# A change to a kernel

A Trainium2 kernel in raw Bass. Each change is traced through the code before it is run; then its result is given, and at the end why.

## The inputs

From the reference program:

~~~python
D_MODEL = 2048
BATCH = 1
SEQ = 256
DEPTH = 1
HEAD_DIM = 64
SWA_Q_HEADS = D_MODEL // (2 * HEAD_DIM)
SWA_KV_HEADS = max(1, SWA_Q_HEADS // 8)
SWA_GROUP = SWA_Q_HEADS // SWA_KV_HEADS
SWA_WINDOW = 128
SWA_BLOCK = 128
MOBA_HEADS = D_MODEL // (2 * HEAD_DIM)
MOBA_BLOCK = 256
MOBA_TOPK = 3
MOBA_Q_CHUNK = 32
N_HEADS = SWA_Q_HEADS + MOBA_HEADS
D_SWA = SWA_Q_HEADS * HEAD_DIM
D_SWA_KV = SWA_KV_HEADS * HEAD_DIM
D_MOBA = MOBA_HEADS * HEAD_DIM
D_MIX = D_SWA + D_MOBA
D_QKV = D_SWA + 2 * D_SWA_KV + 3 * D_MOBA
SPLIT_POINTS = [D_SWA, D_SWA + D_SWA_KV, D_SWA + 2 * D_SWA_KV,
                D_SWA + 2 * D_SWA_KV + D_MOBA, D_SWA + 2 * D_SWA_KV + 2 * D_MOBA]
REL_BUCKETS = 32
REL_MAX_DISTANCE = 2048
N_GROUPS = 4
EXPERTS_PER_GROUP = 8
N_EXPERTS = N_GROUPS * EXPERTS_PER_GROUP
D_EXPERT = 512
EXPERT_TOPK = 2
EPS = 1e-6
NEG = -1e30
SCALE = 1.0 / math.sqrt(HEAD_DIM)
kernel_name = 'hybrid_swa_sink_moba_hmoe_adaln'
_drawn_inputs = setup_inputs
def setup_inputs(seed: int = 0) -> dict:
    key = jax.random.key(seed)
    ks = jax.random.split(key, 20)
    def nrm(k, shape, scale):
        return jax.random.normal(k, shape, jnp.float32) * scale
    d = D_MODEL
    return {
        'x': nrm(ks[0], (BATCH, SEQ, d), 1.0),
        'c': nrm(ks[1], (BATCH, d), 1.0),
        'rel_bias': nrm(ks[2], (REL_BUCKETS, N_HEADS), 0.5),
        'w_ada': nrm(ks[3], (DEPTH, d, 6 * d), 0.5 * d ** -0.5),
        'b_ada': nrm(ks[4], (DEPTH, 6 * d), 0.1),
        'norm1_g': 1.0 + nrm(ks[5], (DEPTH, d), 0.02),
        'norm2_g': 1.0 + nrm(ks[6], (DEPTH, d), 0.02),
        'w_qkv': nrm(ks[7], (DEPTH, d, D_QKV), d ** -0.5),
        'attn_sinks': nrm(ks[8], (DEPTH, SWA_Q_HEADS), 0.5),
        'swa_out_g': 1.0 + nrm(ks[9], (DEPTH, D_SWA), 0.02),
        'moba_out_g': 1.0 + nrm(ks[10], (DEPTH, D_MOBA), 0.02),
        'w_o': nrm(ks[11], (DEPTH, D_MIX, d), D_MIX ** -0.5),
        'w_group': nrm(ks[12], (DEPTH, d, N_GROUPS), d ** -0.5),
        'b_group': nrm(ks[13], (DEPTH, N_GROUPS), 0.01),
        'w_expert_router': nrm(ks[14], (DEPTH, d, N_EXPERTS), d ** -0.5),
        'b_expert_router': nrm(ks[15], (DEPTH, N_EXPERTS), 0.01),
        'w_gate': nrm(ks[16], (DEPTH, N_EXPERTS, d, D_EXPERT), d ** -0.5),
        'w_up': nrm(ks[17], (DEPTH, N_EXPERTS, d, D_EXPERT), d ** -0.5),
        'w_down': nrm(ks[18], (DEPTH, N_EXPERTS, D_EXPERT, d), D_EXPERT ** -0.5),
        'final_g': 1.0 + nrm(ks[19], (d,), 0.02),
    }
def setup_inputs(seed=0):
    import zlib
    import numpy as np
    out = dict(_drawn_inputs(seed))
    spreads = {}
    factors = {'norm1_g': 6.597,
     'norm2_g': 4.979,
     'attn_sinks': 8.0,
     'swa_out_g': 8.0,
     'moba_out_g': 8.0,
     'b_group': 8.0,
     'b_expert_router': 27.238,
     'final_g': 8.372}
    for name, (base, spread) in spreads.items():
        noise = np.random.default_rng([zlib.crc32(name.encode()), seed]).standard_normal(out[name].shape)
        drawn = base * np.exp(spread * noise) if base else spread * noise
        out[name] = __import__('jax').numpy.asarray(drawn.astype(out[name].dtype))
    for name, factor in factors.items():
        out[name] = (out[name] * factor).astype(out[name].dtype)
    return out
~~~

## The kernel

This version passes the check below. Parts that the changes do not touch are left out, as marked.

~~~python
import math
from contextlib import ExitStack
import numpy as np
import concourse.bass as bass
from concourse import mybir
F32 = mybir.dt.float32
I32 = mybir.dt.int32
ALU = mybir.AluOpType
ACT = mybir.ActivationFunctionType
AX = mybir.AxisListType
P = 128
D = 2048
T = 256
H = T // P
KT = D // P
HD = 64
NHA, NHB = 16, 16
NH = NHA + NHB
KVA = 2
# ... lines 20 to 22 left out
G, EPG = 4, 8
# ... lines 24 to 27 left out
EPS = 1e-6
NEG = -1e30
LOW = -3.0e38
SCALE = 1.0 / math.sqrt(HD)
# ... lines 32 to 39 stand in the diff
EXP_CHUNKS = 6
# ... lines 41 to 51 left out
GU_END = [k + 4 for k in GU_AT]
DN_END = [k + 2 for k in DN_AT]
C_ID, C_TRI, C_ONE = 0, P, 2 * P
# ... lines 55 to 61 left out
def constants():
# ... lines 63 to 74 left out
    bad = np.zeros((NH, UL), np.float32)
    bad[:NHA, (dist < 0) | (dist >= WINDOW)] = NEG
    bad[NHA:, dist < 0] = NEG
# ... lines 78 to 108 stand in the diff
    qkv_v = w_qkv[0].rearrange("(t p) n -> p t n", p=P)
    wo_v = w_o[0].rearrange("(t p) n -> p t n", p=P)
# ... lines 111 to 115 left out
    with ExitStack() as ctx:
        def sb(name, n, dt=F32):
            return ctx.enter_context(nc.sbuf_tensor(name, [P, n], dt))
        def sem(name):
            return ctx.enter_context(nc.semaphore(name))
        ring = sb("ring", RING * SLOT)
        r12 = sb("r12", 2 * H * D + SLOTS)
        r1, r2 = r12[:, 0:H * D], r12[:, H * D:2 * H * D]
# ... lines 124 to 134 stand in the diff
        def slot(s):
            return ring[:, s * SLOT:(s + 1) * SLOT]
        x0 = r1.rearrange("p (h n) -> p h n", h=H)
# ... lines 138 to 144 stand in the diff
        hTc = r12[:, 0:KT * PAIRS].rearrange("p (k n) -> p k n", n=PAIRS)
# ... lines 146 to 161 stand in the diff
        RT0 = o
        yd = W[:, 0:D]
        EQ = W[:, 2048:2560].rearrange("p (h n) -> p h n", h=H)
# ... lines 165 to 174 left out
        ident = cst[:, C_ID:C_ID + P]
        rev = cst[:, C_REV:C_REV + P]
        tri = cst[:, C_TRI:C_TRI + P]
        ones = cst[:, C_ONE:C_ONE + P]
        iota = cst[:, C_IOTA:C_IOTA + SLOTS]
# ... lines 180 to 191 stand in the diff
        esink = small(NHA * 2).rearrange("p (h t) -> p h t", t=2)
        part = small(H * WO_CHUNKS).rearrange("p (h c) -> p h c", h=H)
        posx, gatex = (small(H * (E + 4)).rearrange("p (h e) -> p h e", h=H) for _ in range(2))
# ... lines 195 to 209 left out
        R_gm, R_v1, R_v2, R_m, R_e2, R_w1 = (rt(H) for _ in range(6))
        R_mem, R_dst = rt(H, E), rt(H, E)
        R_d1, R_d2 = rt(H), rt(H)
# ... lines 213 to 224 stand in the diff
        aff_act, aff_dve = sem("aff_act"), sem("aff_dve")
        silu_e, silu_c = sem("silu_e"), sem("silu_c")
        accd, mod_ps, mod_ok, mod_out, mod_in = sem("accd"), sem("mod_ps"), sem("mod_ok"), sem("mod_out"), sem("mod_in")
        qkv_ok = sem("qkv_ok")
        s_ps, lg_ok, nm_ok, p_ok, sum_ok = sem("s_ps"), sem("lg_ok"), sem("nm_ok"), sem("p_ok"), sem("sum_ok")
# ... lines 230 to 232 left out
        x1_ok, x1_ss, xr_ok = sem("x1_ok"), sem("x1_ss"), sem("xr_ok")
# ... lines 234 to 242 left out
        cnt_ps, cnt_ok, base_ps, base_ok, gat_ok, win_ok, pairs_in, pad_ok, shift_ok = (
            sem("cnt_ps"), sem("cnt_ok"), sem("base_ps"), sem("base_ok"), sem("gat_ok"), sem("win_ok"),
            sem("pairs_in"), sem("pad_ok"), sem("shift_ok"))
        fg_in = sem("fg_in")
        fin_in, f_ss, f_ms, f_rt, f_r, o_ok, o_out = (sem("fin_in"), sem("f_ss"), sem("f_ms"), sem("f_rt"),
# ... lines 248 to 256 stand in the diff
                n[0] += 1
# ... lines 258 to 310 stand in the diff
                    t0 = (k // 2) * (KT // 2)
                    return (slot(s).rearrange("p (t n) -> p t n", n=FE), v[e, :, t0:t0 + KT // 2, :])
# ... lines 313 to 319 stand in the diff
                dst, src = expert_chunk(4 * (m // 24) + i, k, (S0 + m) % RING)
                sp.dma_start(dst, src).then_inc(landed[(S0 + m) % RING], 16)
            def final_gain():
                sp.dma_start(fgb, bass.AP(final_g.tensor, final_g.offset, [[0, P], [1, D]])).then_inc(fg_in, 16)
# ... lines 324 to 342 left out
            sp.wait_ge(o_out, 16 * 2 * H)
        @block.gpsimd
        def _(pool):
            pool.dma_start(line, line_d).then_inc(line_in, 16)
# ... lines 347 to 360 stand in the diff
                    pool.dma_start(wr[:, :, 0:G], w_group[0].rearrange("(p t) n -> p t n", t=KT)).then_inc(rw_in, 16)
                    pool.dma_start(wr[:, :, G:NR], w_router[0].rearrange("(p t) n -> p t n", t=KT)).then_inc(rw_in, 16)
# ... lines 363 to 369 stand in the diff
                if pt_ not in (G1, G2):
                    dst = {SH2: B2, SC2: A2}[pt_]
                    pool.dma_start(dst, m_scr[pt_].rearrange("(p t) -> p t", t=KT)).then_inc(mod_in, 16)
# ... lines 373 to 393 left out
        def _(act):
# ... lines 395 to 398 left out
            for h in range(H):
                if h:
                    act.wait_ge(ss_ok, h)
                A.activation(junk, x0[:, h, :], ACT.Square, accum_out=ssum[:, h:h + 1]).then_inc(ss_ok, 1)
            act.wait_ge(ms_ok, 1)
            A.activation(rstd, rstd, ACT.Sqrt).then_inc(rt_ok, 1)
            for i in range(0, KT // 2, 2):
# ... lines 406 to 442 stand in the diff
                             accum_out=psum_[:, h, 0:1])
                last = A.activation(L[:, h % 4, T:384], L[:, h % 4, T:384], ACT.Exp, bias=nmx[:, h, 1:2],
# ... lines 445 to 448 left out
            def pt_evac(h):
# ... lines 450 to 452 left out
                A.activation(PT[:, h % 4, :], PS[:, 2 + h % 2, 0:384], ACT.Copy).then_inc(pt_ok, 1)
            def squares(b):
                act.wait_ge(y_ok, b + 1)
# ... lines 456 to 462 stand in the diff
                    exps(h)
                if 2 <= h < NH + 2:
# ... lines 465 to 472 left out
            for cc in range(WO_CHUNKS):
                act.wait_ge(x1_ok, cc + 1)
                for h in range(H):
                    last = A.activation(sq[:, h * CW:(h + 1) * CW], x1[:, h, cc * CW:(cc + 1) * CW],
                                        ACT.Square, accum_out=part[:, h, cc:cc + 1])
                last.then_inc(x1_ss, 1)
                if cc < WO_CHUNKS - 1:
                    act.wait_ge(x1_ss, cc + 1)
            act.wait_ge(ms_ok, 2)
            A.activation(rstd, rstd, ACT.Sqrt).then_inc(rt_ok, 1)
            act.wait_ge(ab_ok, 2)
            for i in range(0, KT // 2, 2):
                act.wait_ge(tr_ps, KT // 2 + i + 1)
                for r in range(2):
                    t = 2 * i + r
                    last = A.activation(h2T[:, t, :], PS[:, i % 4, r * T:(r + 1) * T], ACT.Identity,
                                        scale=A2[:, t:t + 1], bias=B2[:, t:t + 1])
                last.then_inc(tr_act, 1)
# ... lines 491 to 542 left out
        def _(dve):
# ... lines 544 to 558 left out
            for h in range(H):
                V.tensor_scalar(idr[:, h * P:(h + 1) * P], ident, rstd[:, h:h + 1], None, ALU.mult).then_inc(id_ok, 1)
            for i in range(1, KT // 2, 2):
# ... lines 562 to 614 stand in the diff
                V.tensor_tensor_reduce(out=L[:, h % 4, T:384], in0=PS[:, h % 2, T:384], in1=B[:, P:T], scale=1.0,
                                       scalar=low, op0=ALU.add, op1=ALU.max, accum_out=nmx[:, h, 1:2]).then_inc(lg_ok, 1)
                dve.wait_ge(lg_ok, h + 1)
                V.tensor_scalar(nmx[:, h, :], nmx[:, h, :], -1.0, None, ALU.mult).then_inc(nm_ok, 1)
# ... lines 619 to 642 left out
            dve.wait_ge(y_ok, NH // 2)
            for b in range(KT):
                i = b // (KT // 2)
# ... lines 646 to 662 stand in the diff
            dve.wait_ge(rt_ok, 2)
            link(V.reciprocal(rstd, rstd))
            for h in range(H):
                V.tensor_scalar(idr[:, h * P:(h + 1) * P], ident, rstd[:, h:h + 1], None, ALU.mult).then_inc(id_ok, 1)
            dve.wait_ge(mod_in, 16 * 3)
            V.scalar_tensor_tensor(A2, A2, 1.0, g2T, ALU.add, ALU.mult).then_inc(ab_ok, 1)
            dve.wait_ge(ab_ok, 2)
            for i in range(1, KT // 2, 2):
                dve.wait_ge(tr_ps, KT // 2 + i + 1)
                for t in (2 * i, 2 * i + 1):
# ... lines 673 to 680 stand in the diff
            dve.wait_ge(rt_ps, 1)
            dve.wait_ge(mod_out, 16 * 4)
# ... lines 683 to 823 left out
        def _(pe):
# ... lines 825 to 827 left out
            def transposes(rows, done_act, done_dve):
                for i in range(KT // 2):
# ... lines 830 to 833 left out
                    for r in range(2):
                        for h in range(H):
                            last = mm(PS[:, i % 4, r * T + h * P:r * T + (h + 1) * P],
# ... lines 837 to 902 stand in the diff
# ... lines 903 to 917 left out
            def square_sums(b):
                pe.wait_ge(sq_ok, b + 1)
# ... lines 920 to 926 stand in the diff
                if 2 <= h < NH + 2:
# ... lines 928 to 932 left out
            for cc in range(WO_CHUNKS):
# ... lines 934 to 936 left out
                for h in range(H):
                    for t in range(KT):
                        if cc == 0 and h == 0:
# ... lines 940 to 946 stand in the diff
            pe.wait_ge(rw_in, 64)
            for t in range(KT):
                pe.wait_ge((tr_act, tr_dve)[t // 2 % 2], KT // 4 + t // 4 + 1)
# ... lines 950 to 974 left out
# ... lines 975 to 981 stand in the diff
# ... lines 982 to 1051 left out
def kernel(**inputs):
# ... lines 1053 to 1062 left out
    for name, a in arrays.items():
        args.append(nc.dram_tensor(name, a.shape, _mybir.dt.from_np(a.dtype), kind="ExternalInput").ap())
    shape = arrays["in_x"].shape
    args.append(nc.dram_tensor("out_0", shape, _mybir.dt.float32, kind="ExternalOutput").ap())
# ... lines 1067 to 1069 left out
~~~

## The check

Each version is built for the chip and then run in the instruction-level simulator with its race detector on. The run must end, and the outputs must be finite and agree with the reference within bounds. A version can fail by a data race, a semaphore race, a deadlock, NaN or inf, wrong values, a read of memory that it has not written, or a refusal by the build. The simulator fills memory that was never written with NaN and refuses most reads of bytes that still belong to an earlier tile. The race detector takes semaphore waits and drains, with what follows from them, as order. Queue order serves between TensorE's matmuls and transposes, except in the row-tile case below; on another engine it does not order a compute instruction's write after an earlier compute instruction's read, whatever the distance. It also counts as data races, when nothing orders them, two engines on one PSUM bank and 32-partition quadrant, reads included; two matmuls from different row tiles of one tiling mode into one bank and quadrant; and two Pool instructions in which different Q7 cores both read or both write the same 16 partitions, the cores being counted from each operand's start partition. A wait on an engine's compute instruction covers its earlier compute instructions. Most reads of SBUF or PSUM bytes last written under another tensor's name are refused, padding included.

## Change 1, to the kernel above

~~~diff
--- before.py
+++ after.py
@@ -32,8 +32,12 @@
 RING = 8
 SLOT = 4096
 CW = 256
-QKV_CHUNKS = (NHA * HD + 2 * KVA * HD + 3 * NHB * HD) // CW
+QT = 4
+QC = QT * P
+COLS = [0, (NHA + 2 * KVA) * HD, (NHA + 2 * KVA + NHB) * HD, (NHA + 2 * KVA + 2 * NHB) * HD]
+QKV_CHUNKS = QT * len(COLS) + 1
 WO_CHUNKS = D // CW
+WO_STEP = 4
 ADA_CHUNKS = KT // 2
 SH1, SC1, G1, SH2, SC2, G2 = range(6)
 UL = 384
@@ -78,31 +82,47 @@
     line[:, UL:] = bad
     return c, line
 def stream_plan():
-    order = [("ada", (part, j), "pe") for part in (SH1, SC1) for j in range(ADA_CHUNKS)]
-    vec = [("adv", (part, j), "dve") for part in (G1, SH2, SC2) for j in range(ADA_CHUNKS)]
-    done = 0
-    for c in range(QKV_CHUNKS):
-        order.append(("qkv", c, "pe"))
-        upto = min(len(vec), (c + 1) * len(vec) // (QKV_CHUNKS - 2))
-        order += vec[done:upto]
-        done = upto
-    order += [("bias", 0, "bias"), ("bias", 1, "bias"), ("x", 0, "x")]
+    order = []
+    place = {"a": 0, "w": 0}
+    def add(kind, i, who, half):
+        order.append((kind, i, who, (0 if half == "a" else 4) + place[half] % 4))
+        place[half] += 1
+    late = iter([(pt_, j) for pt_ in (G1, SH2, SC2, G2) for j in range(ADA_CHUNKS)])
+    for q in range(QT + 1):
+        if q <= 1:
+            for k in range(4):
+                add("ada", (q, k), "ada", "a")
+        if q < QT:
+            for k in range(4):
+                add("qkv", (q, k), "qkv", "w")
+                if 1 <= q and k < 3:
+                    add("adv", next(late), "adv", "a")
+        if 1 <= q < QT - 1:
+            for k in range(4):
+                add("ada", (q + 1, k), "ada", "a")
+    add("qkv", (QT, 0), "qkv", "w")
+    for _ in range(2 * ADA_CHUNKS - 9):
+        add("adv", next(late), "adv", "a")
+    add("bias", 0, "bias", "w")
+    add("bias", 1, "bias", "w")
+    add("x", 0, "x", "w")
     for c in range(WO_CHUNKS):
-        order += [("wo", c, "pe"), ("adv", (G2, c), "dve")]
-    number = {(k, i): n for n, (k, i, _) in enumerate(order)}
-    seen, free = {}, []
-    for _, _, who in order:
+        add("wo", c, "pe", "w")
+        add("adv", next(late), "adv", "a")
+        add("adv", next(late), "adv", "a")
+    number, held, seen, count = {}, {}, {}, [0] * RING
+    for kind, i, who, s in order:
         seen[who] = seen.get(who, 0) + 1
-        free.append((who, seen[who]))
-    return order, number, free
+        count[s] += 32 if kind == "ada" else 16
+        number[kind, i] = (s, len(held.setdefault(s, [])) + 1, count[s])
+        held[s].append((who, seen[who]))
+    return order, number, held, count
 def layer_kernel(nc, x, c, rel_bias, w_ada, b_ada, norm1_g, norm2_g, w_qkv, attn_sinks, swa_out_g,
                  moba_out_g, w_o, w_group, b_group, w_router, b_router, w_gate, w_up, w_down,
                  final_g, cst_d, line_d, out):
-    order, number, free_at = stream_plan()
-    N0 = len(order)
-    PE0 = sum(who == "pe" for _, _, who in order)
-    assert N0 % 2 == 0
-    S0 = N0 % RING
+    order, number, held, BEFORE = stream_plan()
+    PE0 = WO_STEP * WO_CHUNKS
+    S0 = 0
     x_v = x[0].rearrange("(h p) n -> p h n", p=P)
     out_v = out[0].rearrange("(h p) n -> p h n", p=P)
     ada_v = w_ada[0].rearrange("(p t) n -> p t n", t=KT)
@@ -124,11 +144,10 @@
         r3 = sb("r3", H * D)
         W = sb("W", 7424)
         cst = sb("cst", C_N)
-        vrow = sb("vrow", P)
         gysq = sb("gysq", H * CW + 2 * T)
         gy, sq = gysq[:, 0:H * CW], gysq[:, H * CW:H * CW + 2 * T]
         idr = sb("idr", H * P)
-        sm = sb("sm", 576)
+        sm = sb("sm", 608)
         ovi = sb("ovi", 1, I32)
         base_i = sb("base_i", ROUNDS * E, I32)
         PS = ctx.enter_context(nc.psum_tensor("PS", [P, 8, 512], F32))
@@ -138,7 +157,7 @@
         qT = r1.rearrange("p (b t) -> p b t", t=T)
         hT = r2.rearrange("p (k t) -> p k t", t=T)
         yT = hT
-        kTb = r3[:, :].rearrange("p (b t) -> p b t", t=T)
+        kTb = r3[:, 0:NHB // 2 * T].rearrange("p (b t) -> p b t", t=T)
         h2T = qT
         x1 = r3[:, :].rearrange("p (h n) -> p h n", h=H)
         acc = x1
@@ -146,16 +165,18 @@
         VW = (KVA + NHB) * HD
         v_sb = W[:, 0:H * VW].rearrange("p (h n) -> p h n", h=H)
         o = H * VW
-        kTa = W[:, o:o + 2 * KVA * T].rearrange("p (b t) -> p b t", t=T)
+        kTa = W[:, o:o + KVA * T].rearrange("p (b t) -> p b t", t=T)
         o += 2 * KVA * T
         L = W[:, o:o + 4 * 384].rearrange("p (b t) -> p b t", b=4)
         PT = W[:, o + 4 * 384:o + 8 * 384].rearrange("p (b t) -> p b t", b=4)
         ada_acc = W[:, o:o + D]
+        first_acc = W[:, 6400:6400 + 2 * QC]
         mrow = W[:, o + D:o + D + 512]
         brow = W[:, o + D + 512:o + D + 1024]
         line = W[0:NH, o:o + 2 * UL]
         relb = W[0:BUCKETS, o + 2 * UL:o + 2 * UL + NH]
         u_sb = W[0:NH, o + 2 * UL + NH:o + 3 * UL + NH]
+        vrow = W[:, 2816:2944]
         g1b = W[:, 0:D]
         wr = W[:, o - 4 * T:o - 4 * T + KT * NR].rearrange("p (t n) -> p t n", n=NR)
         lgT = W[0:NR, o - 4 * T + KT * NR:o - 4 * T + KT * NR + T]
@@ -180,12 +201,12 @@
         at = [0]
         def small(n):
             at[0] += n
-            assert at[0] <= 576
+            assert at[0] <= 608
             return sm[:, at[0] - n:at[0]]
         ssum, rstd = small(H), small(H)
         cT, cE = small(KT), small(KT)
-        g1T, goT, g2T = small(KT), small(KT), small(KT)
-        g1goT = sm[:, at[0] - 3 * KT:at[0] - KT]
+        g1T, goT, bshT, bscT, g2T = small(KT), small(KT), small(KT), small(KT), small(KT)
+        cols4 = sm[:, at[0] - 5 * KT:at[0] - KT]
         A1, B1, A2, B2 = small(KT), small(KT), small(KT), small(KT)
         sink = small(NHA)
         nmx, psum_, rden = (small(NH * 2).rearrange("p (h t) -> p h t", t=2) for _ in range(3))
@@ -213,12 +234,12 @@
         FG = (S0 + EXP_CHUNKS * E - RING) % RING
         fgb, sqr = slot(FG)[:, 0:D], r12[:, 0:512]
         x_in, cst_in, small_in, line_in = sem("x_in"), sem("cst_in"), sem("small_in"), sem("line_in")
-        c_in, brow1_in, vrow_in, vec_ps, mc_ps, mc_ok = (sem(n) for n in ("c_in", "brow1_in", "vrow_in", "vec_ps", "mc_ps", "mc_ok"))
+        c_in, vrow_in, vec_ps, mc_ps, mc_ok, first_ok, qb_ps = (
+            sem(n) for n in ("c_in", "vrow_in", "vec_ps", "mc_ps", "mc_ok", "first_ok", "qb_ps"))
         landed = [sem(f"landed{s}") for s in range(RING)]
         pe_chunk = sem("pe_chunk")
         ab_ok = sem("ab_ok")
         brow_in = sem("brow_in")
-        kz = sem("kz")
         u_ps, u_ok, u_out = sem("u_ps"), sem("u_ok"), sem("u_out")
         ss_ok, ms_ok, rt_ok, id_ok = sem("ss_ok"), sem("ms_ok"), sem("rt_ok"), sem("id_ok")
         tr_ps, tr_act, tr_dve = sem("tr_ps"), sem("tr_act"), sem("tr_dve")
@@ -248,9 +269,9 @@
                                                     sem("f_r"), sem("o_ok"), sem("o_out"))
         v_ch, a_ch = sem("v_ch"), sem("a_ch")
         def on_ring(eng, kind, i):
-            n = number[kind, i]
-            eng.wait_ge(landed[n % RING], 16 * (n // RING + 1))
-            return slot(n % RING)
+            s, _, value = number[kind, i]
+            eng.wait_ge(landed[s], value)
+            return slot(s)
         def chain(eng, s):
             n = [0]
             def link(ins):
@@ -258,53 +279,65 @@
                 ins.then_inc(s, 1)
                 eng.wait_ge(s, n[0])
             return link
-        MADE = [SH1, SC1, G1, SH2, SC2, G2]
-        SUM_AFTER = {}
-        for i, pt_ in enumerate((G1, SH2, SC2)):
-            n = number["adv", (pt_, ADA_CHUNKS - 1)]
-            SUM_AFTER.setdefault(min([q for q in range(QKV_CHUNKS) if number["qkv", q] > n],
-                                     default=QKV_CHUNKS - 1), []).append(pt_)
-        NQ = NHA * HD // CW
-        BQ, BK, BV = NQ + 1, NQ + 1 + NHB * HD // CW, NQ + 1 + 2 * NHB * HD // CW
+        MADE = [G1, SH2, SC2, G2]
         CPB = CW // P
+        QB = 4 * QT
+        UNITS = [2, 1, 2, 2, 1, 2, 2, 1, 2, 1]
         block = ctx.enter_context(nc.Block())
         def quadrant_rows(pt_):
             return bass.AP(b_ada.tensor, b_ada.offset + pt_ * D, [[512, 4], [0, 32], [1, 512]])
+        def query(k, b):
+            b0 = k * NHA // 2 + b * CPB
+            return qT[:, b0:b0 + CPB, :].rearrange("p b (h t) -> p (b h) t", h=H)
+        def backwards(ps):
+            return bass.AP(ps.tensor, ps.offset + P - 1, [list(ps.ap[0]), [P, 2 * CPB], [-1, P]])
+        def value(b):
+            return v_sb[:, b // 2, P + b % 2 * 512:P + b % 2 * 512 + 512]
         @block.sync
         def _(sp):
             sp.dma_start(cT, c[0].rearrange("(p t) -> p t", t=KT)).then_inc(c_in, 16)
             sp.dma_start(cst[:, :], cst_d[:, 0:C_N]).then_inc(cst_in, 16)
-            for pt_, dst in ((SH1, brow), (SC1, sq[:, :])):
-                sp.dma_start(dst, quadrant_rows(pt_)).then_inc(brow1_in, 16)
+            sp.dma_start(x0, x_v).then_inc(x_in, 16)
             sp.dma_start(vrow[0:KT, :], norm1_g[0].rearrange("(t p) -> t p", p=P)).then_inc(vrow_in, 16)
             for i, v in enumerate((swa_out_g, moba_out_g)):
                 sp.dma_start(vrow[KT + i * KT // 2:KT + (i + 1) * KT // 2, :],
                              v[0].rearrange("(t p) -> t p", p=P)).then_inc(vrow_in, 16)
-            sp.dma_start(x0, x_v).then_inc(x_in, 16)
+            sp.dma_start(vrow[2 * KT:4 * KT, :], b_ada[0, 0:2 * D].rearrange("(t p) -> t p", p=P)).then_inc(vrow_in, 16)
             def read_by(sp, who, count):
-                s, each = {"pe": (pe_chunk, 1), "dve": (accd, 2), "bias": (lg_ok, NH // 2), "x": (xr_ok, 1)}[who]
-                sp.wait_ge(s, each * count)
-            def load(n, dst, src):
-                if n >= RING:
-                    who, count = free_at[n - RING]
-                    read_by(sp, who, count)
-                sp.dma_start(dst, src).then_inc(landed[n % RING], 16)
-            for n, (kind, i, _) in enumerate(order):
-                s = slot(n % RING)
-                if kind in ("ada", "adv"):
+                s, each = {"pe": (pe_chunk, WO_STEP), "qkv": (qb_ps, 4), "ada": (first_ok, 4), "adv": (accd, 2), "bias": (lg_ok, NH // 2),
+                           "x": (xr_ok, 1)}[who]
+                sp.wait_ge(s, QT * QB + 1 if who == "qkv" and count == QKV_CHUNKS else each * count)
+            def load(s, turn, dst, src):
+                if turn > 1:
+                    read_by(sp, *held[s][turn - 2])
+                sp.dma_start(dst, src).then_inc(landed[s], 16)
+            for kind, i, _, s in order:
+                here, turn = slot(s), number[kind, i][1]
+                if kind == "ada":
+                    q, k = i
+                    rows4 = here.rearrange("p (t a n) -> p t a n", t=4, a=2)
+                    for a in (SH1, SC1):
+                        n0 = a * D + q * QC
+                        load(s, turn if a == SH1 else 1, rows4[:, :, a], ada_v[:, 4 * k:4 * k + 4, n0:n0 + QC])
+                elif kind == "adv":
                     src = ada_v[:, 2 * i[1]:2 * i[1] + 2, i[0] * D:(i[0] + 1) * D]
-                    load(n, s.rearrange("p (t n) -> p t n", t=2), src)
+                    load(s, turn, here.rearrange("p (t n) -> p t n", t=2), src)
                 elif kind == "qkv":
-                    load(n, s.rearrange("p (t n) -> p t n", t=KT), qkv_v[:, :, i * CW:(i + 1) * CW])
+                    q, k = i
+                    if q == QT:
+                        load(s, turn, here.rearrange("p (t n) -> p t n", t=KT), qkv_v[:, :, NHA * HD:NHA * HD + CW])
+                    else:
+                        load(s, turn, here.rearrange("p (t n) -> p t n", t=QT),
+                             qkv_v[:, QT * q:QT * q + QT, COLS[k]:COLS[k] + 1024])
                 elif kind == "bias":
                     if i == 0:
                         sp.wait_ge(u_out, 16)
                     src = bass.AP(u_scr.tensor, u_scr.offset + i * 16 * UL, [[1, P], [UL, 16], [1, T]])
-                    load(n, s.rearrange("p (h k) -> p h k", h=16), src)
+                    load(s, turn, here.rearrange("p (h k) -> p h k", h=16), src)
                 elif kind == "x":
-                    load(n, s.rearrange("p (h n) -> p h n", h=H), x_v)
+                    load(s, turn, here.rearrange("p (h n) -> p h n", h=H), x_v)
                 else:
-                    load(n, s.rearrange("p (t n) -> p t n", t=KT), wo_v[:, :, i * CW:(i + 1) * CW])
+                    load(s, turn, here.rearrange("p (t n) -> p t n", t=KT), wo_v[:, :, i * CW:(i + 1) * CW])
             def expert_chunk(e, k, s):
                 if k < 4:
                     v = (gate_v, up_v)[k % 2]
@@ -313,7 +346,7 @@
                 return (slot(s).rearrange("p (t n) -> p t n", n=D), down_v[e, :, 2 * (k - 4):2 * (k - 4) + 2, :])
             for m in range(EXP_CHUNKS * E):
                 if m < RING:
-                    read_by(sp, *free_at[N0 + m - RING])
+                    read_by(sp, *held[m][-1])
                 else:
                     sp.wait_ge(pe_chunk, PE0 + m - RING + 1)
                 i, k = GROUP[m % 24]
@@ -347,14 +380,13 @@
             pool.dma_start(relb, rel_bias).then_inc(line_in, 16)
             pool.dma_start(g2T, norm2_g[0].rearrange("(p t) -> p t", t=KT)).then_inc(small_in, 16)
             pool.dma_start(sink, bass.AP(attn_sinks.tensor, attn_sinks.offset, [[0, P], [1, NHA]])).then_inc(small_in, 16)
-            nc.gpsimd.memset(r3[:, :], 0.0).then_inc(kz, 1)
             nc.gpsimd.memset(r12[:, KT * PAIRS:KT * PAIRS + SLOTS], 0.0).then_inc(pad_ok, 1)
-            nc.gpsimd.memset(W[:, H * VW:H * VW + 2 * KVA * T], 0.0).then_inc(kz, 1)
             pool.wait_ge(u_ok, 1)
             pool.dma_start(u_scr, u_sb).then_inc(u_out, 16)
-            for i, pt_ in enumerate(MADE[2:]):
-                pool.wait_ge(mod_ok, i + 2 if i else 1)
-                if pt_ == G2:
+            for i, pt_ in enumerate(MADE):
+                if i:
+                    pool.wait_ge(mod_ok, i)
+                if pt_ == SC2:
                     pool.wait_ge(y_ok, NH // 2)
                     pool.dma_start(g1b, bass.AP(m_scr.tensor, m_scr.offset + G1 * D, [[0, P], [1, D]])).then_inc(mod_in, 16)
                     pool.dma_start(iota_pairs, cst_d[:, C_N:C_N + PAIRS]).then_inc(pairs_in, 16)
@@ -363,7 +395,7 @@
                     pool.dma_start(rb[:, 0:G], bass.AP(b_group.tensor, b_group.offset, [[0, P], [1, G]])).then_inc(rw_in, 16)
                     pool.dma_start(rb[:, G:NR], bass.AP(b_router.tensor, b_router.offset, [[0, P], [1, E]])).then_inc(rw_in, 16)
                 pool.dma_start(brow, quadrant_rows(pt_)).then_inc(brow_in, 16)
-                pool.wait_ge(mod_ok, i + 3)
+                pool.wait_ge(mod_ok, i + 1)
                 rows = bass.AP(mrow.tensor, mrow.offset, [[mrow.ap[0][0] * 32, 4], [1, 512]])
                 pool.dma_start(m_scr[pt_].rearrange("(q n) -> q n", q=4), rows).then_inc(mod_out, 16)
                 pool.wait_ge(mod_out, 16 * (i + 1))
@@ -406,37 +438,37 @@
                 act.wait_ge(tr_ps, i + 1)
                 A.activation(hT[:, 2 * i:2 * i + 2, :], PS[:, i % 4, :].rearrange("p (k t) -> p k t", k=2),
                              ACT.Copy).then_inc(tr_act, 1)
-            act.wait_ge(ab_ok, 1)
-            act.wait_ge(tr_act, KT // 4)
-            act.wait_ge(tr_dve, KT // 4)
-            for t in range(0, KT, 2):
-                A.activation(hT[:, t, :], hT[:, t, :], ACT.Identity, scale=A1[:, t:t + 1],
-                             bias=B1[:, t:t + 1]).then_inc(aff_act, 1)
-            for cc in range(QKV_CHUNKS):
-                act.wait_ge(pe_chunk, 2 * ADA_CHUNKS + cc + 1)
-                ps = PS[:, cc % 4, :]
-                ps2 = ps.rearrange("p (b t) -> p b t", b=2)
-                if cc < NQ or BQ <= cc < BK:
-                    b0 = cc * CPB if cc < NQ else NHA // 2 + (cc - BQ) * CPB
-                    back = bass.AP(ps.tensor, ps.offset + P - 1, [list(ps.ap[0]), [P, 2 * CPB], [-1, P]])
-                    A.activation(qT[:, b0:b0 + CPB, :].rearrange("p b (h t) -> p (b h) t", h=H), back, ACT.Copy,
-                                 scale=SCALE).then_inc(qkv_ok, 1)
-                elif cc == NQ:
-                    act.wait_ge(kz, 2)
-                    for g in range(KVA):
-                        for r in range(2):
-                            A.activation(kTa[64 * r:64 * r + 64, 2 * g + r, :], ps[64 * g:64 * g + 64, 0:T], ACT.Copy)
-                    A.activation(v_sb[:, :, 0:P], ps[:, T:2 * T].rearrange("p (h n) -> p h n", h=H),
-                                 ACT.Copy).then_inc(qkv_ok, 1)
-                elif cc < BV:
-                    b0 = (cc - BK) * CPB
-                    for r in range(2):
-                        dst = kTb[64 * r:64 * r + 64, 2 * b0 + r:2 * b0 + r + 3:2, :]
-                        last = A.activation(dst, ps2[64 * r:64 * r + 64], ACT.Copy)
-                    last.then_inc(qkv_ok, 1)
-                else:
-                    n0 = P + (cc - BV) * CW
-                    A.activation(v_sb[:, :, n0:n0 + CW], ps2, ACT.Copy).then_inc(qkv_ok, 1)
+            def affine(q):
+                act.wait_ge(ab_ok, q + 1)
+                if q == 0:
+                    act.wait_ge(tr_act, KT // 4)
+                    act.wait_ge(tr_dve, KT // 4)
+                for t in (QT * q, QT * q + 2):
+                    A.activation(hT[:, t, :], hT[:, t, :], ACT.Identity, scale=A1[:, t:t + 1],
+                                 bias=B1[:, t:t + 1]).then_inc(aff_act, 1)
+            affine(0)
+            for k in range(4):
+                if k == 3:
+                    affine(1)
+                for b in range(4):
+                    n = 4 * k + b
+                    act.wait_ge(qb_ps, n + 1)
+                    ps = PS[:, n % 4, :]
+                    if k < 2:
+                        A.activation(query(k, b), backwards(ps), ACT.Copy, scale=SCALE).then_inc(qkv_ok, 1)
+                    elif k == 2:
+                        A.activation(kTb[:, 2 * b:2 * b + 2, :], ps.rearrange("p (b t) -> p b t", b=2),
+                                     ACT.Copy).then_inc(qkv_ok, 1)
+                    else:
+                        A.activation(value(b), ps, ACT.Copy).then_inc(qkv_ok, 1)
+            affine(2)
+            affine(3)
+            act.wait_ge(qb_ps, QT * QB + 1)
+            ps = PS[:, 0, :]
+            for g in range(KVA):
+                for r in range(2):
+                    A.activation(kTa[64 * r:64 * r + 64, g, :], ps[64 * g:64 * g + 64, 0:T], ACT.Copy)
+            A.activation(v_sb[:, :, 0:P], ps[:, T:2 * T].rearrange("p (h n) -> p h n", h=H), ACT.Copy).then_inc(qkv_ok, 1)
             def exps(h):
                 act.wait_ge(nm_ok, h + 1)
                 A.activation(L[:, h % 4, 0:T], L[:, h % 4, 0:T], ACT.Exp, bias=nmx[:, h, 0:1],
@@ -456,7 +488,7 @@
                 if b >= 2:
                     act.wait_ge(yss_ps, b - 1)
                 A.activation(sq[:, b % 2 * T:(b % 2 + 1) * T], yT[:, b, :], ACT.Square).then_inc(sq_ok, 1)
-            act.wait_ge(mod_out, 16 * 3)
+            act.wait_ge(mod_out, 16 * 2)
             act.wait_ge(small_in, 32)
             for h in range(NH + 4):
                 if h < NH:
@@ -562,53 +594,95 @@
                 dve.wait_ge(tr_ps, i + 1)
                 V.tensor_copy(hT[:, 2 * i:2 * i + 2, :], PS[:, i % 4, :].rearrange("p (k t) -> p k t", k=2)).then_inc(tr_dve, 1)
             def mod_row(i):
-                dve.wait_ge(*((brow1_in, 32) if i < 2 else (brow_in, 16 * (i - 1))))
-                if i > 2:
-                    dve.wait_ge(mod_out, 16 * (i - 2))
-                V.tensor_tensor(mrow, PS[:, 6, :], sq[:, :] if i == 1 else brow, ALU.add).then_inc(mod_ok, 1)
+                dve.wait_ge(mod_ps, i + 1)
+                dve.wait_ge(brow_in, 16 * (i + 1))
+                if i:
+                    dve.wait_ge(mod_out, 16 * i)
+                V.tensor_tensor(mrow, PS[:, 6, :], brow, ALU.add).then_inc(mod_ok, 1)
             dve.wait_ge(vec_ps, 1)
-            V.tensor_copy(g1goT, PS[:, 5, 0:2 * KT])
-            for i in range(2):
-                dve.wait_ge(pe_chunk, ADA_CHUNKS * (i + 1))
-                mod_row(i)
-                dve.wait_ge(mc_ps, i + 1)
-                cols = PS[:, 7, :].rearrange("p (j q r) -> p q j r", j=4, q=4)[:, :, :, 0]
-                V.tensor_copy((B1, A1)[i].rearrange("p (q j) -> p q j", q=4), cols).then_inc(mc_ok, 1)
-            dve.wait_ge(mc_ok, 2)
-            V.scalar_tensor_tensor(A1, A1, 1.0, g1T, ALU.add, ALU.mult).then_inc(ab_ok, 1)
-            dve.wait_ge(ab_ok, 1)
-            dve.wait_ge(tr_act, KT // 4)
-            dve.wait_ge(tr_dve, KT // 4)
-            for t in range(1, KT, 2):
-                V.tensor_scalar(hT[:, t, :], hT[:, t, :], A1[:, t:t + 1], B1[:, t:t + 1], ALU.mult, ALU.add).then_inc(aff_dve, 1)
-            ada_n = [0]
-            def ada_chunk(pt_, j):
-                w = on_ring(dve, "adv", (pt_, j)).rearrange("p (t n) -> p t n", t=2)
-                for r in range(2):
-                    t = 2 * j + r
-                    if t == 0:
-                        if pt_ != G1:
-                            dve.wait_ge(mod_ps, MADE.index(pt_) - 2)
-                        ins = V.tensor_scalar(ada_acc, w[:, 0, :], cT[:, 0:1], None, ALU.mult)
-                    else:
-                        dve.wait_ge(accd, ada_n[0])
-                        ins = V.scalar_tensor_tensor(ada_acc, w[:, r, :], cT[:, t:t + 1], ada_acc, ALU.mult, ALU.add)
-                    ins.then_inc(accd, 1)
-                    ada_n[0] += 1
+            link(V.tensor_copy(cols4, PS[:, 5, 0:4 * KT]))
+            link(V.tensor_scalar_add(bscT, bscT, 1.0))
+            first_n, ada_n = [0], [0]
+            def first_row(q, t):
+                w = on_ring(dve, "ada", (q, t // 4)).rearrange("p (t n) -> p t n", t=4)[:, t % 4]
+                if t == 0:
+                    if q:
+                        dve.wait_ge(mc_ps, q)
+                    ins = V.tensor_scalar(first_acc, w, cT[:, 0:1], None, ALU.mult)
+                else:
+                    dve.wait_ge(first_ok, first_n[0])
+                    ins = V.scalar_tensor_tensor(first_acc, w, cT[:, t:t + 1], first_acc, ALU.mult, ALU.add)
+                ins.then_inc(first_ok, 1)
+                first_n[0] += 1
+            def shift_scale(q):
+                ts = slice(QT * q, QT * q + QT)
+                dve.wait_ge(mc_ps, q + 1)
+                V.tensor_tensor(B1[:, ts], PS[:, 4, 0:QT], bshT[:, ts], ALU.add).then_inc(mc_ok, 1)
+                V.tensor_tensor(A1[:, ts], PS[:, 4, QT:2 * QT], bscT[:, ts], ALU.add).then_inc(mc_ok, 1)
+                dve.wait_ge(mc_ok, 2 * q + 2)
+                V.tensor_tensor(A1[:, ts], A1[:, ts], g1T[:, ts], ALU.mult).then_inc(ab_ok, 1)
+                dve.wait_ge(ab_ok, q + 1)
+                if q == 0:
+                    dve.wait_ge(tr_act, KT // 4)
+                    dve.wait_ge(tr_dve, KT // 4)
+                for t in (QT * q + 1, QT * q + 3):
+                    V.tensor_scalar(hT[:, t, :], hT[:, t, :], A1[:, t:t + 1], B1[:, t:t + 1], ALU.mult,
+                                    ALU.add).then_inc(aff_dve, 1)
+            def ada_row(pt_, t):
+                w = on_ring(dve, "adv", (pt_, t // 2)).rearrange("p (t n) -> p t n", t=2)[:, t % 2]
+                if t == 0:
+                    if pt_ != G1:
+                        dve.wait_ge(mod_ps, MADE.index(pt_))
+                    ins = V.tensor_scalar(ada_acc, w, cT[:, 0:1], None, ALU.mult)
+                else:
+                    dve.wait_ge(accd, ada_n[0])
+                    ins = V.scalar_tensor_tensor(ada_acc, w, cT[:, t:t + 1], ada_acc, ALU.mult, ALU.add)
+                ins.then_inc(accd, 1)
+                ada_n[0] += 1
+            def add_part(q, n):
+                k, b = n // 4, n % 4
+                dve.wait_ge(qb_ps, QB * q + n + 1)
+                ps = PS[:, n % 4, :]
+                if k < 2:
+                    V.scalar_tensor_tensor(query(k, b), backwards(ps), SCALE, query(k, b), ALU.mult,
+                                           ALU.add).then_inc(qkv_ok, 1)
+                elif k == 2:
+                    at_ = kTb[:, 2 * b:2 * b + 2, :]
+                    V.tensor_tensor(at_, ps.rearrange("p (b t) -> p b t", b=2), at_, ALU.add).then_inc(qkv_ok, 1)
+                else:
+                    V.tensor_tensor(value(b), ps, value(b), ALU.add).then_inc(qkv_ok, 1)
+            early = iter([(pt_, t) for pt_ in (G1, SH2) for t in range(KT)])
+            for t in range(KT):
+                first_row(0, t)
+            shift_scale(0)
             dve.wait_ge(u_out, 16)
-            for i, pt_ in enumerate((G1, SH2, SC2)):
-                for j in range(ADA_CHUNKS):
-                    ada_chunk(pt_, j)
-                dve.wait_ge(mod_ps, i + 1)
-                mod_row(2 + i)
+            for q in range(QT):
+                if q:
+                    dve.wait_ge(qkv_ok, QB * q)
+                t = 0
+                for n in range(QB):
+                    if q:
+                        add_part(q, n)
+                    if q < QT - 1:
+                        if n < len(UNITS):
+                            for _ in range(UNITS[n]):
+                                first_row(q + 1, t)
+                                t += 1
+                        else:
+                            ada_row(*next(early))
+                        if n == 12:
+                            shift_scale(q + 1)
+                    elif n >= 2:
+                        ada_row(*next(early))
+                        if ada_n[0] == KT + 6:
+                            mod_row(0)
+            assert next(early, None) is None
+            mod_row(1)
             def logits(h):
                 dve.wait_ge(s_ps, h + 1)
-                if h % 16 == 0:
-                    n = number["bias", h // 16]
-                    dve.wait_ge(landed[n % RING], 16 * (n // RING + 1))
                 if h >= 4:
                     dve.wait_ge(pt_ps, h - 3)
-                B = slot(number["bias", h // 16] % RING).rearrange("p (h k) -> p h k", h=16)[:, h % 16, :]
+                B = on_ring(dve, "bias", h // 16).rearrange("p (h k) -> p h k", h=16)[:, h % 16, :]
                 low = sink[:, h:h + 1] if h < NHA else LOW
                 V.tensor_tensor_reduce(out=L[:, h % 4, 0:T], in0=PS[:, h % 2, 0:T], in1=B, scale=1.0, scalar=low,
                                        op0=ALU.add, op1=ALU.max, accum_out=nmx[:, h, 0:1])
@@ -646,17 +720,21 @@
                 V.scalar_tensor_tensor(yT[:, b, :], yT[:, b, :], goT[:, b:b + 1], sq[:, i * T:(i + 1) * T],
                                        ALU.mult, ALU.mult).then_inc(yn_ok, 1)
             gyv = gy[:, :].rearrange("p (h n) -> p h n", h=H)
+            rows = iter([(pt_, t) for pt_ in (SC2, G2) for t in range(KT)])
             for cc in range(WO_CHUNKS):
-                dve.wait_ge(pe_chunk, 2 * ADA_CHUNKS + QKV_CHUNKS + cc + 1)
+                dve.wait_ge(pe_chunk, WO_STEP * (cc + 1))
                 if cc == 0:
                     dve.wait_ge(xr_ok, 1)
-                    dve.wait_ge(mod_in, 16 * 3)
+                    dve.wait_ge(mod_in, 16 * 2)
                 cols = slice(cc * CW, (cc + 1) * CW)
                 gb = g1b[:, cols].unsqueeze(1).to_broadcast([P, H, CW])
                 link(V.tensor_tensor(gyv, PS[:, cc % 4, :].rearrange("p (h n) -> p h n", h=H), gb, ALU.mult))
                 ins = V.tensor_tensor(x1[:, :, cols], x1[:, :, cols], gyv, ALU.add)
                 ins.then_inc(x1_ok, 1)
-                ada_chunk(G2, cc)
+                for i in range(4):
+                    ada_row(*next(rows))
+                if cc == 4:
+                    mod_row(2)
             dve.wait_ge(x1_ss, WO_CHUNKS)
             link(V.reduce_sum(ssum, part, axis=AX.X))
             V.tensor_scalar(rstd, ssum, 1.0 / D, EPS, ALU.mult, ALU.add).then_inc(ms_ok, 1)
@@ -673,8 +751,7 @@
                     last = V.tensor_scalar(h2T[:, t, :], PS[:, i % 4, t % 2 * T:(t % 2 + 1) * T], A2[:, t:t + 1],
                                            B2[:, t:t + 1], ALU.mult, ALU.add)
                 last.then_inc(tr_dve, 1)
-            dve.wait_ge(mod_ps, 4)
-            mod_row(5)
+            mod_row(3)
             link(V.memset(posx[:, :, E:E + 4], -1.0))
             link(V.memset(gatex[:, :, E:E + 4], 0.0))
             dve.wait_ge(rw_in, 64)
@@ -837,66 +914,73 @@
                                       rows(h, 2 * i + r), idr[:, h * P:(h + 1) * P],
                                       start=True, stop=True)
                     last.then_inc(tr_ps, 1)
-            pe.wait_ge(vrow_in, 48)
+            pe.wait_ge(vrow_in, 64)
             pe.wait_ge(cst_in, 16)
-            mm(PS[:, 5, 0:2 * KT], vrow[0:2 * KT, :], ident[0:2 * KT, 0:2 * KT], start=True, stop=True).then_inc(vec_ps, 1)
+            mm(PS[:, 5, 0:4 * KT], vrow[0:4 * KT, :], ident[0:4 * KT, 0:4 * KT], start=True, stop=True).then_inc(vec_ps, 1)
             pe.wait_ge(id_ok, H)
             pe.wait_ge(x_in, 16)
             transposes(lambda h, t: x0[:, h, t * P:(t + 1) * P], lambda i: (i + 2) // 2, lambda i: (i + 1) // 2)
-            pe.wait_ge(silu_c, 1)
-            with pe.Fori(0, 2) as i:
-                for j in range(ADA_CHUNKS):
-                    pe.wait_ge(landed[j], 16 * i + 16)
-                    w = slot(j).rearrange("p (t n) -> p t n", t=2)
-                    for r in range(2):
-                        for q in range(4):
-                            last = mm(PS[32 * q:32 * q + 32, 6, :], cT[:, 2 * j + r:2 * j + r + 1].to_broadcast([P, 32]),
-                                      w[:, r, 512 * q:512 * q + 512], start=(j + r == 0), stop=(j + r == ADA_CHUNKS))
-                    last.then_inc(pe_chunk, 1)
-                pe.wait_ge(mod_ok, i + 1)
-                for j in range(4):
-                    last = nc.tensor.transpose(PS[:, 7, j * P:(j + 1) * P], mrow[:, j * P:(j + 1) * P], ident)
-                last.then_inc(mc_ps, 1)
             def sum_part(i):
                 pe.wait_ge(accd, 2 * ADA_CHUNKS * (i + 1))
-                pe.wait_ge(mod_ok, 2 + i)
+                if i:
+                    pe.wait_ge(mod_ok, i)
                 for q in range(4):
                     last = mm(PS[32 * q:32 * q + 32, 6, :], ones[:, 0:32], ada_acc[:, 512 * q:512 * q + 512],
                               start=True, stop=True)
                 last.then_inc(mod_ps, 1)
-            n_sum = 0
-            for cc in range(QKV_CHUNKS):
-                w = on_ring(pe, "qkv", cc).rearrange("p (t n) -> p t n", t=KT)
-                if cc >= 4:
-                    pe.wait_ge(qkv_ok, cc - 3)
-                ps = PS[:, cc % 4, :]
-                for sub in range(2):
-                    if cc < BV and not (cc == NQ and sub == 1):
-                        for t in range(KT):
-                            if cc == 0 and sub == 0:
-                                pe.wait_ge((aff_act, aff_dve)[t % 2], t // 2 + 1)
-                            last = mm(ps[:, sub * T:(sub + 1) * T], w[:, t, sub * P:(sub + 1) * P], hT[:, t, :],
-                                      start=(t == 0), stop=(t == KT - 1))
-                    elif cc == NQ:
-                        for h in range(H):
-                            for t in range(KT):
-                                last = mm(ps[:, T + h * P:T + (h + 1) * P], hT[:, t, h * P:(h + 1) * P], w[:, t, P:2 * P],
-                                          start=(t == 0), stop=(t == KT - 1))
-                    else:
-                        for t in range(KT):
-                            last = mm(ps[:, sub * CW:(sub + 1) * CW], hT[:, t, sub * P:(sub + 1) * P], w[:, t, :],
-                                      start=(t == 0), stop=(t == KT - 1))
-                last.then_inc(pe_chunk, 1)
-                for _ in SUM_AFTER.get(cc, ()):
-                    sum_part(n_sum)
-                    n_sum += 1
-            pe.wait_ge(qkv_ok, QKV_CHUNKS)
+            def column_sums(q):
+                pe.wait_ge(first_ok, KT * (q + 1))
+                if q:
+                    pe.wait_ge(mc_ok, 2 * q)
+                for j in range(2 * QT):
+                    last = mm(PS[:, 4, j:j + 1], first_acc[:, j * P:(j + 1) * P], ones[:, 0:1], start=True, stop=True)
+                last.then_inc(mc_ps, 1)
+            pe.wait_ge(tr_act, KT // 4)
+            pe.wait_ge(tr_dve, KT // 4)
+            column_sums(0)
+            for q in range(QT):
+                pe.wait_ge(aff_act, 2 * q + 2)
+                pe.wait_ge(aff_dve, 2 * q + 2)
+                for k in range(4):
+                    w = on_ring(pe, "qkv", (q, k)).rearrange("p (t n) -> p t n", t=QT)
+                    if k == 3 and q < QT - 1:
+                        column_sums(q + 1)
+                    for b in range(4):
+                        n = QB * q + 4 * k + b
+                        if n >= 4:
+                            pe.wait_ge(qkv_ok, n - 3)
+                        ps = PS[:, n % 4, :]
+                        if k < 3:
+                            for sub in range(2):
+                                for t in range(QT):
+                                    last = mm(ps[:, sub * T:(sub + 1) * T], w[:, t, (2 * b + sub) * P:(2 * b + sub + 1) * P],
+                                              hT[:, QT * q + t, :], start=(t == 0), stop=(t == QT - 1))
+                        else:
+                            h, n0 = b // 2, b % 2 * 512
+                            for t in range(QT):
+                                last = mm(ps, hT[:, QT * q + t, h * P:(h + 1) * P], w[:, t, n0:n0 + 512],
+                                          start=(t == 0), stop=(t == QT - 1))
+                        last.then_inc(qb_ps, 1)
+                    if q == QT - 1 and k == 1:
+                        sum_part(0)
+            w = on_ring(pe, "qkv", (QT, 0)).rearrange("p (t n) -> p t n", t=KT)
+            pe.wait_ge(qkv_ok, QT * QB - 3)
+            for t in range(KT):
+                mm(PS[:, 0, 0:T], w[:, t, 0:P], hT[:, t, :], start=(t == 0), stop=(t == KT - 1))
+            for h in range(H):
+                for t in range(KT):
+                    last = mm(PS[:, 0, T + h * P:T + (h + 1) * P], hT[:, t, h * P:(h + 1) * P], w[:, t, P:2 * P],
+                              start=(t == 0), stop=(t == KT - 1))
+            last.then_inc(qb_ps, 1)
+            sum_part(1)
+            pe.wait_ge(qkv_ok, QT * QB + 1)
             def scores(h):
                 if h >= 2:
                     pe.wait_ge(lg_ok, h - 1)
-                k = kTa[:, 2 * (h // (NHA // KVA)) + h % 2, :] if h < NHA else kTb[:, h - NHA, :]
-                mm(PS[:, h % 2, 0:T], qT[:, h // 2, P:T], k, start=True, stop=True)
-                mm(PS[:, h % 2, T:384], qT[:, h // 2, 0:P], k[:, 0:P], start=True, stop=True).then_inc(s_ps, 1)
+                r = slice(64 * (h % 2), 64 * (h % 2) + 64)
+                k = kTa[r, h // (NHA // KVA), :] if h < NHA else kTb[r, (h - NHA) // 2, :]
+                mm(PS[:, h % 2, 0:T], qT[r, h // 2, P:T], k, start=True, stop=True)
+                mm(PS[:, h % 2, T:384], qT[r, h // 2, 0:P], k[:, 0:P], start=True, stop=True).then_inc(s_ps, 1)
             def transpose_p(h):
                 pe.wait_ge(pn_ok, h + 1)
                 if h >= 2:
@@ -920,7 +1004,7 @@
                 i, n = divmod(b, KT // 2)
                 mm(PS[:, 6 + i, 0:T], ones, sq[:, b % 2 * T:(b % 2 + 1) * T], start=(n == 0),
                    stop=(n == KT // 2 - 1)).then_inc(yss_ps, 1)
-            pe.wait_ge(mod_ok, 5)
+            pe.wait_ge(mod_ok, 2)
             for h in range(NH + 5):
                 if h < NH:
                     scores(h)
@@ -940,7 +1024,9 @@
                             pe.wait_ge(yn_ok, t + 1)
                         last = mm(PS[:, cc % 4, h * CW:(h + 1) * CW], yT[:, t, h * P:(h + 1) * P], w[:, t, :],
                                   start=(t == 0), stop=(t == KT - 1))
-                last.then_inc(pe_chunk, 1)
+                last.then_inc(pe_chunk, WO_STEP)
+                if cc == 5:
+                    sum_part(2)
             pe.wait_ge(id_ok, 2 * H)
             pe.wait_ge(x1_ok, WO_CHUNKS)
             transposes(lambda h, t: x1[:, h, t::KT], lambda i: KT // 4 + (i + 2) // 2, lambda i: KT // 4 + (i + 1) // 2)
@@ -975,7 +1061,7 @@
             pe.wait_ge(hg_dve, KT // 2)
             def chunk_at(g, m):
                 s = (S0 + m) % RING
-                pe.wait_ge(landed[s], 16 * (N0 // RING + 1 + (S0 + m) // RING) + 48 * g)
+                pe.wait_ge(landed[s], BEFORE[s] + 16 * (1 + (S0 + m) // RING) + 48 * g)
                 return s
             def scatter(p):
                 pe.wait_ge(selT_ok, p + 1)
~~~

### Trace

1. Hunks in order.
 - Constants: `QT = 4`, `QC = 512`, `COLS` = 0, 1280, 2304, 3328; `QKV_CHUNKS` = 17.
 - `stream_plan`: ring split into "a" slots 0-3 and "w" slots 4-7, with a per-slot `landed` count.
 - Buffers: `vrow` moves into `W[:, 2816:2944]`, `first_acc` takes `W[:, 6400:7424]`, `sm` is 608, `kTa` and `kTb` lose their zero-padded halves.
 - Semaphores: `first_ok` and `qb_ps` arrive; `kz` and `brow1_in` go.
 - SP: new loads and release rules.
 - Pool: memsets of keys go; `MADE` has four parts; `g1b` moves to the SC2 turn.
 - ACT: `affine(q)`, evacuation of quarter 0, final chunk.
 - DVE: `first_row`, `shift_scale`, `ada_row`, `add_part`; attention and output-projection counts.
 - PE: `column_sums`, four quarters over banks 0-3, `sum_part` moved; scores on 64-row slices.

2. Space and layout. H*VW = 2*18*64 = 2304, so `kTa` covers 2304..2816 and `o` = 3328. `vrow` lies in the gap. `ada_acc` is 3328..5376, `mrow` to 5888, `brow` to 6400, `first_acc` to 7424, the width of `W`. Nothing overlaps `first_acc` among the names whose ranges are printed. All 64 rows of `vrow` are loaded (16, 8, 8, 32), and `pe.wait_ge(vrow_in, 64)` counts those four DMAs.

3. Are the halved keys still what the scores need? `kTb[:, 2 * b:2 * b + 2, :]` stores two blocks of 256 columns, with head h in partitions 64*(h%2), and `kTa[64 * r:64 * r + 64, g, :]` is filled for both r. `k = kTa[r, ...]` and `qT[r, ...]` share start partitions. Even heads write bank 0 from row 0 and odd heads bank 1 from row 64, so two row tiles never share a bank here; the padding memset is not needed.

4. Ring. An "ada" entry posts two DMAs, so `count[s] += 32`, and the reader waits for the whole sum. The second load passes turn 1 and needs no release, as it fills the same slot. adv 0 goes to slot 0 after ada (1,0), released by `first_ok` 4*5 = 20. qkv (1,2) needs `qb_ps` 12, which PE reaches in quarter 0 before `column_sums(1)`. No cycle in the early loads.

5. Quarter 0 on DVE. `UNITS` has 10 entries summing to 16, so n = 0..9 issue all of `first_row(1, ...)`, and n = 10..15 issue six `ada_row` calls. At n = 12 `shift_scale(1)` waits `mc_ps` 2. PE runs `column_sums(1)` ahead of k = 3 once `first_ok` is 32, which n = 9 has given. ACT's `affine(1)` then has `ab_ok` 2. PE n = 12 asks `qkv_ok` 9, and ACT has supplied up to 12. This quarter runs.

6. Quarter 1. DVE waits `qkv_ok` 16, adds 16 parts and makes rows 6..11 (0-based) at n = 10..15. Only part G1 is touched, so `if t == 0` does not fire. PE n = 31 asks `qkv_ok` 28. Quarter 1 completes with `qkv_ok` 32 and 12 rows done.

7. Quarter 2. Rows 12, 13, 14, 15 fall on n = 10, 11, 12, 13, and `shift_scale(3)` runs at n = 12. Row 16 falls on n = 14 and is (SH2, 0), so t is 0. There `dve.wait_ge(mod_ps, MADE.index(pt_))` is a wait for `mod_ps` 1. Who raises it by then? Only `last.then_inc(mod_ps, 1)` in `sum_part`, and the first call sits under `if q == QT - 1 and k == 1: sum_part(0)`, after PE has issued n = 48..55.

8. Can PE reach that call while DVE stands at n = 14? In quarter 3 `aff_act` and `aff_dve` 8 are available, since `shift_scale(3)` finished at n = 12 and ACT runs `affine(3)`. Each block then waits `qkv_ok` n - 3: n = 48 asks 45, 49 asks 46, 50 asks 47, 51 asks 48.

9. Count `qkv_ok` with DVE blocked. ACT gave 16 in quarter 0, DVE gave 16 in quarter 1, and in quarter 2 `add_part(2, n)` ran for n = 0..14, giving 15. The total is 47. `add_part(2, 15)`, which would make it 48, comes after the blocked `ada_row` in DVE's program. ACT's only other increment follows `act.wait_ge(qb_ps, QT * QB + 1)`, that is 65.

10. PE therefore stops at block 51 on `qkv_ok` 48, DVE stops in front of row 16 on `mod_ps` 1, and each holds what the other needs. Is another engine able to raise either? Pool waits on `mod_ok` 1, and `mod_row(0)` is at `ada_n` = 22, later on DVE. SP only raises `landed`. The cycle closes on every timing.

11. Remaining places. In the output projection, G2 row 0 at cc = 4 waits `mod_ps` 3, given after PE cc = 5; if PE's elided bank-reuse wait is the usual four-bank one, `x1_ok` 2 is enough and that part runs. `mod_in` 32 before cc = 0 is met by SH2 and `g1b`, and SC2's transfer cannot be issued earlier than `mod_ok` 3.

12. Another place: `ab_ok` now reaches 4 through `shift_scale`, yet the A2 update still ends with `dve.wait_ge(ab_ok, 2)` and ACT still has `act.wait_ge(ab_ok, 2)` before reading `A2`. Those waits pass before `V.scalar_tensor_tensor(A2, ...)` has run. `tr_ps` comes from PE after `id_ok` 2*H, which DVE raises ahead of the A2 write, so ACT's read is not ordered after it. DVE's own read is also uncovered; the Trainium skill's Vector engine page says that the drain does not make a same-engine read-after-write safe. This would be a data race, but it lies after attention.

13. Ranking: the cycle of steps 7 to 10 is certain and comes during the quartered projection, long before `A2` is used. The forecast is a hang there, with DVE on `mod_ps` 1 and PE on `qkv_ok` 48; the `ab_ok` race would be next if execution got that far.

Verdict before the run: it deadlocks (chance of passing: 2 in 100).

### Result

The version deadlocked.

~~~text
DeadlockException: Deadlock detected!
simulate(): machine quiescent with 44 timeline(s) still parked — deadlock:
  core 0 I-1143: parked on SemWait { wait: SyncWait { sync_type: semaphore, id: 110, ant_name: Some("qb_ps"), wait_mode: sem_ge_imm, wait_value: Some(65), wait_reg: None }, receive_overhead_ns: 8 }
  core 0 I-150: parked on SemWait { wait: SyncWait { sync_type: semaphore, id: 110, ant_name: Some("qb_ps"), wait_mode: sem_ge_imm, wait_value: Some(52), wait_reg: None }, receive_overhead_ns: 0 }
  core 0 I-2011: parked on SemWait { wait: SyncWait { sync_type: semaphore, id: 137, ant_name: Some("mod_ps"), wait_mode: sem_ge_imm, wait_value: Some(1), wait_reg: None }, receive_overhead_ns: 7 }
  core 0 I-3870: parked on SemWait { wait: SyncWait { sync_type: semaphore, id: 141, ant_name: Some("qkv_ok"), wait_mode: sem_ge_imm, wait_value: Some(48), wait_reg: None }, receive_overhead_ns: 29 }
[cut]
~~~

## Trying a fix

Steps 7 to 10 found this: of the printed waits, `mod_ps` 1 is DVE's and `qkv_ok` 48 is PE's; the message is cut. `sum_part(0)` must run before block 51; after block 47 its inputs suffice. Step 12's stale `ab_ok` 2 must count five on both engines.

~~~diff
--- before.py
+++ after.py
@@ -513,5 +513,5 @@
             act.wait_ge(ms_ok, 2)
             A.activation(rstd, rstd, ACT.Sqrt).then_inc(rt_ok, 1)
-            act.wait_ge(ab_ok, 2)
+            act.wait_ge(ab_ok, QT + 1)
             for i in range(0, KT // 2, 2):
                 act.wait_ge(tr_ps, KT // 2 + i + 1)
@@ -745,5 +745,5 @@
             dve.wait_ge(mod_in, 16 * 3)
             V.scalar_tensor_tensor(A2, A2, 1.0, g2T, ALU.add, ALU.mult).then_inc(ab_ok, 1)
-            dve.wait_ge(ab_ok, 2)
+            dve.wait_ge(ab_ok, QT + 1)
             for i in range(1, KT // 2, 2):
                 dve.wait_ge(tr_ps, KT // 2 + i + 1)
@@ -962,5 +962,5 @@
                                           start=(t == 0), stop=(t == QT - 1))
                         last.then_inc(qb_ps, 1)
-                    if q == QT - 1 and k == 1:
+                    if q == QT - 2 and k == 3:
                         sum_part(0)
             w = on_ring(pe, "qkv", (QT, 0)).rearrange("p (t n) -> p t n", t=KT)
~~~

PE issues block 47 on `qkv_ok` 44, then `sum_part(0)` waits `accd` 16, which DVE reaches at n = 13 of quarter 2 without a later block. Row 16 can then start. The `ab_ok` total is four plus one, so a wait for 5 covers the `A2` write. The risk is a fault in code that the hang hid, such as the changed bank users or the left-out `silu_c` producer, now that PE's wait on it is gone. Chance of passing: 77 in 100.

The patched version passed the check.

The run confirms the moved `sum_part(0)` and the two raised `ab_ok` waits together; none was run alone, and nothing was run on a chip. The patch cures the fault. It gives up an overlap: PE now holds block 48 until G1's last row. The cause's "must run before block 51" holds only while row 16 stays in quarter 2; holding that row back on DVE is another place to mend. The forecast's `silu_c` risk was a guess at left-out lines.

## Why change 1 failed

The rule comes from the code: a wait is met only by increments that can be issued without passing that wait. Before the change ACT raised each `qkv_ok`, so DVE's waits for `mod_ps` did not stand in front of the `qkv_ok` increments that PE's blocks waited for. A chip would hang too: the debugging page of the Trainium skill lists unsatisfiable semaphore waits as a cause of hangs.

The trace in hindsight. The forecast was right, and steps 7 to 9 decided it. One side remark is false: step 10 says "SP only raises `landed`", while SP's DMAs also raise `c_in`, `cst_in`, `x_in`, `vrow_in`, `fg_in` and `o_out`; none of these feeds the cycle. Step 11 rested partly on left-out lines for the bank-reuse wait, and said so. Step 12's second fault was never reached in the failing run, so no run showed it; the patched version lacks it, since both waits became `QT + 1`.

To carry over. When work on two engines is interleaved anew, take each wait inside the interleaved loop, find every line that raises its semaphore, and count whether enough of those increments can be reached with what the waiting engine has issued so far. When a semaphore gains earlier increments, recount every later wait on it.
